# A change to a kernel

A Trainium2 kernel in Tile. Each change is traced through the code before it is run; then its result is given, and at the end why.

## The inputs

From the reference program:

~~~python
D_MODEL = 1024
BATCH = 1
SEQ = 256
DEPTH = 1
MOBA_HEADS = 8
MOBA_HEAD_DIM = 64
MOBA_WIDTH = MOBA_HEADS * MOBA_HEAD_DIM
MOBA_ROT_DIM = MOBA_HEAD_DIM // 4
MOBA_BLOCK = 256
MOBA_TOPK = 3
MOBA_Q_CHUNK = 128
MLA_HEADS = 8
MLA_NOPE = 64
MLA_ROPE = 32
MLA_V = 64
MLA_Q_LORA = 384
MLA_KV_LORA = 256
MLA_WIDTH = MLA_HEADS * MLA_V
MLA_Q_BLOCK = 128
ROPE_THETA = 500000.0
D_FF = 4 * D_MODEL
EPS = 1e-6
IN_WIDTH = 3 * MOBA_WIDTH + MLA_Q_LORA + MLA_KV_LORA + MLA_ROPE + 2 * D_MODEL
D_MIX = D_MODEL
D_A = D_MIX // 2
D_B = D_MIX - D_A
A_GROUPS = 8
A_GROUP_DIM = D_A // A_GROUPS
CHUNK = 128
B_HEADS = 8
HEAD_DIM = D_B // B_HEADS
DILATED_BRANCHES = ((128, 1), (512, 4), (2048, 16))
ROPE_THETA_2 = 10000.0
D_IN = 2 * D_A + 3 * D_B
N_KEYS = 128
N_EXPERTS = N_KEYS * N_KEYS
PEER_HEADS = 8
PEER_TOPK = 16
D_KEY = 256
PEER_TOKEN_BLOCK = 128
_drawn_inputs = setup_inputs
def setup_inputs(seed=0):
    out = dict(first_inputs(seed))
    for name, value in second_inputs(seed + 1).items():
        if name != "x":
            out[name + "_2"] = value
    return out
def setup_inputs(seed=0):
    import zlib
    import numpy as np
    out = dict(_drawn_inputs(seed))
    spreads = {}
    factors = {'b_gate': 8.0,
     'norm1_g_2': 3.334,
     'ln_v_g_2': 18.437,
     'ln_v_b_2': 17.411,
     'b_spatial_2': 18.636,
     'out_norm_a_g_2': 20.526,
     'out_norm_b_g_2': 18.256,
     'norm2_g_2': 14.881,
     'final_norm_g_2': 8.361}
    for name, (base, spread) in spreads.items():
        noise = np.random.default_rng([zlib.crc32(name.encode()), seed]).standard_normal(out[name].shape)
        drawn = base * np.exp(spread * noise) if base else spread * noise
        out[name] = __import__('jax').numpy.asarray(drawn.astype(out[name].dtype))
    for name, factor in factors.items():
        out[name] = (out[name] * factor).astype(out[name].dtype)
    return out
~~~

## The kernel

This version passes the check below. Parts that the changes do not touch are left out, as marked.

~~~python
from contextlib import ExitStack
import numpy as np
import concourse.bass as bass
import concourse.tile as tile
from concourse import mybir
from concourse._compat import with_exitstack
F32 = mybir.dt.float32
F32R = mybir.dt.float32r
I32 = mybir.dt.int32
U32 = mybir.dt.uint32
AF = mybir.ActivationFunctionType
OP = mybir.AluOpType
# ... lines 13 to 15 left out
P = 128
S = 256
TB = 2
D = 1024
KB = 8
EPS = 1e-6
NEG = -1.0e30
LOW = -3.0e38
NE = 16384
# ... lines 25 to 32 stand in the diff
C_I50 = C_FREQ + 24
C_TOK = C_I50 + 50
C_N = C_TOK + 2
STAIR = [(0, 0, 1, 16), (16, 1, 1, 8), (24, 2, 1, 5), (29, 3, 1, 4), (33, 4, 1, 3), (36, 5, 3, 2), (42, 8, 8, 1)]
NCAND = 50
# ... lines 38 to 44 stand in the diff
    for tb in range(TB):
        i = tb * P + np.arange(P)[:, None]
        j = np.arange(S)[None, :]
        n = (np.abs(i - j) <= 64).astype(np.float64) + ((i - j) % 4 == 0) + ((i - j) % 16 == 0)
        c[:, C_DIL + tb * S:C_DIL + (tb + 1) * S] = np.where(n > 0, 8.0 * np.log(np.maximum(n, 1.0)), NEG)
    inv = np.float32(1.0) / (np.float32(10000.0) ** (np.arange(0, 64, 2, dtype=np.float32) / np.float32(64)))
    for tb in range(TB):
        ang = (tb * P + np.arange(P, dtype=np.float32))[:, None] * inv[None, :]
        c[:, C_R2 + tb * 64:C_R2 + tb * 64 + 32] = np.cos(ang)
        c[:, C_R2 + tb * 64 + 32:C_R2 + tb * 64 + 64] = np.sin(ang)
    for o, r in ((0, 16), (8, 32)):
        f = np.float32(500000.0) ** (-np.arange(r // 2, dtype=np.float32) * np.float32(2.0 / r))
        c[:, C_FREQ + o:C_FREQ + o + r // 2] = f
    c[:, C_I50:C_I50 + NCAND] = np.arange(NCAND)
    c[:, C_TOK] = np.arange(P)
    c[:, C_TOK + 1] = P + np.arange(P)
    return c
@with_exitstack
def block_kernel(ctx: ExitStack, tc: tile.TileContext, a, out, dbg=None):
    nc = tc.nc
    vec, act, pe, pool = nc.vector, nc.scalar, nc.tensor, nc.gpsimd
    const = ctx.enter_context(tc.tile_pool(name="const", bufs=1))
    ring = ctx.enter_context(tc.tile_pool(name="ring", bufs=1))
    small = ctx.enter_context(tc.tile_pool(name="small", bufs=4))
    hp = ctx.enter_context(tc.tile_pool(name="hp", bufs=1))
    ps = ctx.enter_context(tc.tile_pool(name="ps", bufs=1, space=PSUM))
    dram = ctx.enter_context(tc.tile_pool(name="dram", bufs=1, space=DRAM))
    xres = dram.tile([P, TB, D], F32, name="xres")
    gd = dram.tile([NE * S, 1], F32, name="gd")
    def dump(name, t):
# ... lines 75 to 85 stand in the diff
        for n in pieces:
# ... lines 87 to 93 stand in the diff
    def mm3(p, xh, xl, yh, yl, first, last):
        pe.matmul(p, xh, yh, start=first, stop=False)
        pe.matmul(p, xh, yl, start=False, stop=False)
        pe.matmul(p, xl, yh, start=False, stop=last)
    def split(p, h, l):
        act.activation(h, p, AF.Copy)
        vec.tensor_tensor(l, p, h.bitcast(F32), op=OP.subtract)
    def acc(shape):
        return ps.tile(shape, F32, name="acc", bufs=4)
    def mid(shape):
# ... lines 104 to 131 stand in the diff
        g = pl.tile([P, n], F32, name=tag, bufs=2 if tag == "gain" else 1)
        ap = a[name]
        act.dma_start(out=g[:, :n], in_=bass.AP(tensor=ap.tensor, offset=ap.offset, ap=[[0, P], [1, n]]))
        return g[:, :n]
    def transpose_split(src, nk, dsth, dstl):
        for k0 in range(0, nk, 4):
            n = min(4, nk - k0)
            p = tps([P, 4, P])
            for k in range(n):
                pe.transpose(p[:, k, :], src[:, (k0 + k) * P:(k0 + k + 1) * P], ident)
# ... lines 142 to 155 stand in the diff
            vec.tensor_tensor(x[:, c], x[:, c], y[:, c], op=OP.add)
    def project(xh, xl, nk, blocks):
        got = []
        for name, u0, units, w, emit in blocks:
            ws = []
            for n, pieces in enumerate(units):
                for (h, l), c in zip(weights(name, u0 + n, pieces), pieces):
                    ws += [(h[:, j:j + w], l[:, j:j + w]) for j in range(0, c, w)]
            got.append((ws, w, emit))
        for tb in range(TB):
            for ws, w, emit in got:
                p = acc([P, 512])
                for k in range(nk):
                    mm3(p[:, :w], xh[:, tb, k, :], xl[:, tb, k, :], *ws[k], k == 0, k == nk - 1)
                emit(tb, p[:, :w])
    def rows_product(xh, xl, name, done):
        ws = [w for u in range(4) for w in weights(name, u)]
        for tb in range(TB):
            pp = [acc([P, 512]) for b in range(2)]
            for k in range(KB):
                for b in range(2):
# ... lines 177 to 194 stand in the diff
        x1, x2 = src[:, :, :half], src[:, :, half:]
        for d, y1, y2, op in ((dst[:, :, :half], x1, x2, OP.subtract), (dst[:, :, half:], x2, x1, OP.add)):
            t = wk.tile([P, 2, 8, 32], F32, name="rope_t", bufs=2)
            ta, tb_ = t[:, 0, :nh, :half], t[:, 1, :nh, :half]
            vec.tensor_tensor(ta, y1, c, op=OP.mult)
            vec.tensor_tensor(tb_, y2, s, op=OP.mult)
            vec.tensor_tensor(d, ta, tb_, op=op)
    def attention(wk, qT, kT, v, nkt, mask, scale, dst, tb):
        nk = nkt * P
        hg = 512 // nk
        po = acc([P, 512])
        sums = small.tile([P, 8], F32, name="at_sum")
        for gi in range(8 // hg):
            heads = [2 * hg * (gi // 2) + gi % 2 + 2 * n for n in range(hg)]
            p = mid([P, hg, nk])
            for n, h in enumerate(heads):
# ... lines 211 to 217 stand in the diff
            vec.tensor_scalar(m[:, :hg], m[:, :hg], -scale, None, op0=OP.mult)
            for n, h in enumerate(heads):
                act.activation(s[:, n, :], s[:, n, :], AF.Exp, bias=m[:, n:n + 1], scale=scale,
                               accum_out=sums[:, h:h + 1])
            pt = tps([P, 4, P])
            for n in range(hg):
                for kt in range(nkt):
                    pe.transpose(pt[:, n * nkt + kt, :], s[:, n, kt * P:(kt + 1) * P], ident)
            st = wk.tile([P, 4, P], F32, name="at_t", bufs=2)
            act.activation(st, pt, AF.Copy)
            for n, h in enumerate(heads):
# ... lines 229 to 231 left out
        rs = small.tile([P, 8], F32, name="at_r")
        vec.reciprocal(rs, sums)
        vec.tensor_tensor(dst.rearrange("p (h d) -> p h d", h=8), po.rearrange("p (h d) -> p h d", h=8),
                          rs.unsqueeze(2).to_broadcast([P, 8, 64]), op=OP.mult)
    def heads_T(src, nblk, width, dst):
        p = tps([P, 4, P])
        for b in range(nblk):
            pe.transpose(p[:width, b, :], src[:, b * width:(b + 1) * width], ident)
        act.activation(dst[:width], p[:width, :nblk, :], AF.Copy)
    def pair(t):
        return lambda h, tb: t[64 * (h % 2):64 * (h % 2) + 64, tb, h // 2, :]
    def gelu(dst, p, wk):
        c = float(np.sqrt(2.0 / np.pi))
        y = wk.tile([P, 512], F32, name="ge_y", bufs=1)
        x = wk.tile([P, 512], F32, name="ge_x", bufs=1)
        act.activation(y, p, AF.Square)
        act.activation(x, p, AF.Copy)
        vec.tensor_scalar(y, y, 0.044715, 1.0, op0=OP.mult, op1=OP.add)
        vec.tensor_tensor(y, y, x, op=OP.mult)
        act.activation(y, y, AF.Tanh, scale=c)
        vec.tensor_scalar(y, y, 0.5, 0.5, op0=OP.mult, op1=OP.add)
        vec.tensor_tensor(dst, y, x, op=OP.mult)
# ... lines 254 to 299 stand in the diff
    ckl = wk.tile([P, TB, 4, P], F32R, name="obl")
    krr = [wk.tile([P, 1, 32], F32, name=f"krr{tb}") for tb in range(TB)]
    qaT = wk.tile([P, TB, 4, P], F32, name="qaT")
    kaT = wk.tile([P, TB, 4, P], F32, name="kaT")
    va = wk.tile([P, TB, 512], F32, name="va")
# ... lines 305 to 307 left out
    def cnat(p):
        c = wk.tile([P, 512], F32, name="cnat", bufs=2)
        if p is not None:
            act.activation(c[:, :p.shape[1]], p, AF.Copy)
# ... lines 312 to 315 left out
    def emit_ckv(tb, p):
        c = cnat(p)
        rope(krr[tb], c[:, 256:288].rearrange("p (h d) -> p h d", h=1), rcos[:, tb, 8:24], rsin[:, tb, 8:24], 1, 16, wk)
        norm_parts(wk, c[:, :256], 256, gkv, ckh[:, tb], ckl[:, tb])
    def emit_rot(dst):
        def emit(tb, p):
            c = cnat(p)
            rope(c.rearrange("p (h d) -> p h d", h=8)[:, :, :16], p.rearrange("p (h d) -> p h d", h=8)[:, :, :16],
                 rcos[:, tb, 0:8], rsin[:, tb, 0:8], 8, 8, wk)
            heads_T(c, 4, P, dst[:, tb])
        return emit
    def emit_va(tb, p):
        act.activation(va[:, tb, :], p, AF.Copy)
    def emit_uq(b):
        def emit(tb, p):
            c = cnat(p)
            rope(c[:, :384].rearrange("p (h d) -> p h d", h=4)[:, :, 64:],
                 p.rearrange("p (h d) -> p h d", h=4)[:, :, 64:], rcos[:, tb, 8:24], rsin[:, tb, 8:24], 4, 16, wk)
            heads_T(c[:, :384], 4, 96, qbT[:, tb, 4 * b:4 * b + 4, :])
        return emit
    def emit_ukv(b):
        def emit(tb, p):
            pv = p.rearrange("p (h d) -> p h d", h=4)
            c = cnat(None)
            cv = c[:, :384].rearrange("p (h d) -> p h d", h=4)
            act.activation(cv[:, :, :64], pv[:, :, :64], AF.Copy)
            vec.tensor_copy(cv[:, :, 64:], krr[tb].to_broadcast([P, 4, 32]))
            vec.tensor_copy(vb[:, tb, b * 256:(b + 1) * 256].rearrange("p (h d) -> p h d", h=4), pv[:, :, 64:])
            heads_T(c[:, :384], 4, 96, kbT[:, tb, 4 * b:4 * b + 4, :])
# ... lines 345 to 350 stand in the diff
    for b in range(2):
        project(ckh, ckl, 2, [("w_ukv", b, [(1024,)], 512, emit_ukv(b))])
        project(cqh, cql, 3, [("w_uq", b, [(768, 384)], 384, emit_uq(b))])
    oah = wk.tile([P, TB, 4, P], F32R, name="oah")
    oal = wk.tile([P, TB, 4, P], F32R, name="oal")
    obh = wk.tile([P, TB, 4, P], F32R, name="obh")
    obl = wk.tile([P, TB, 4, P], F32R, name="obl")
    caus = [cst[:, C_CAUS + 128:C_CAUS + 256], cst[:, C_CAUS:C_CAUS + 256]]
    gates = wk.tile([P, 16, S], F32, name="gates")
    for tb in range(TB):
# ... lines 361 to 363 left out
    for tb in range(TB):
        o = wk.tile([P, 512], F32, name="onat", bufs=2)
        attention(wk, lambda h, t: qbT[:96, t, h, :], lambda h, t: kbT[:96, t, h, :],
                  lambda kt, h: vb[:, kt, h * 64:(h + 1) * 64], tb + 1, caus[tb], 96.0 ** -0.5, o, tb)
        transpose_split(o, 4, obh[:, tb], obl[:, tb])
    def gate_done(u, p):
# ... lines 370 to 376 stand in the diff
        for n in range(2):
            n8 = 2 * u + n
            pp = [mid([P, S]), mid([P, S])]
            for p, oh, ol, base in ((pp[0], oah, oal, 0), (pp[1], obh, obl, 4)):
                for k in range(4):
                    h, l = (w[:, (base + k) * P:(base + k + 1) * P] for w in ws[n])
                    mm3(p, h, l, oh[:, :, k, :], ol[:, :, k, :], k == 0, k == 3)
            ma = wk.tile([P, S], F32, name="ma", bufs=2)
            mb = wk.tile([P, S], F32, name="mb", bufs=2)
            vec.scalar_tensor_tensor(ma, gates[:, n8, :], 1.0, pp[0], op0=OP.add, op1=OP.mult)
            vec.scalar_tensor_tensor(mb, gates[:, 8 + n8, :], 1.0, pp[1], op0=OP.add, op1=OP.mult)
            vec.tensor_tensor(ma, ma, mb, op=OP.add)
            mv = ma.rearrange("p (b t) -> p b t", b=TB)
            act.activation(mh[:, :, n8, :], mv, AF.Copy, scale=0.5)
            vec.scalar_tensor_tensor(ml[:, :, n8, :], mv, 0.5, mh[:, :, n8, :].bitcast(F32), op0=OP.mult, op1=OP.subtract)
    b1.close()
    b1 = ExitStack()
    wk = b1.enter_context(tc.tile_pool(name="wkm", bufs=1))
    extra.append(wk)
    hh, hl = parts(wk)
    gpm = gain_row(wk, "g_post_mix", D)
    gpr = gain_row(wk, "g_pre_mlp", D)
    def mixed(tb, pp):
        residual(wk, x[tb], pp, gpm)
        norm_parts(wk, x[tb], D, gpr, hh[:, tb], hl[:, tb])
    rows_product(mh, ml, "w_out", mixed)
# ... lines 403 to 414 stand in the diff
        act.activation(r, p, AF.Relu)
        vec.tensor_tensor(r, r, r, op=OP.mult)
        mf[u] = (wk.tile([P, 2, S], F32R, name="mfh", bufs=5), wk.tile([P, 2, S], F32R, name="mfl", bufs=5))
        split(r, *mf[u])
    def down(us, pp, done=None):
        ws = {u: weights("w_down", u) for u in us}
        for tt in ([[0], [1]] if len(us) > 1 else [[0, 1]]):
            for u in us:
                for n in range(2):
                    for tb in tt:
                        t = slice(tb * P, (tb + 1) * P)
                        for b in range(2):
                            c = slice(b * 512, (b + 1) * 512)
                            mm3(pp[tb][b], mf[u][0][:, n, t], mf[u][1][:, n, t], ws[u][n][0][:, c], ws[u][n][1][:, c],
                                u + n == 0, u == 15 and n == 1)
            if done:
                done(tt[0], pp[tt[0]])
    hn, hnl = parts()
# ... lines 433 to 444 stand in the diff
            down([u], pp)
    down(range(16 - LAST, 16), pp, mlp_done)
    dump("x2", x)
    extra.clear()
    b1.close()
    hh, hl = hn, hnl
    b2 = ExitStack()
    wk = b2.enter_context(tc.tile_pool(name="wk2", bufs=1))
    extra.append(wk)
# ... lines 454 to 460 left out
    bsp = const.tile([P, 8], F32, name="bsp")
    act.dma_start(out=bsp, in_=a["b_spatial"])
    skey = const.tile([P, 2, P], F32, name="skey")
    act.dma_start(out=skey, in_=a["sub_keys"])
    lng = gain_row(wk, "ln_v_g", 512, tag="lng")
    lnb = gain_row(wk, "ln_v_b", 512, tag="lnb")
    ong = gain_row(xp, "out_norm_g", D)
    gn2 = gain_row(xp, "norm2_g", D)
    def emit_rot2(dst):
        def emit(tb, p):
            c = wk.tile([P, 512], F32, name="cnat", bufs=2)
            o = C_R2 + tb * 64
            rope(c.rearrange("p (h d) -> p h d", h=8), p.rearrange("p (h d) -> p h d", h=8), cst[:, o:o + 32],
                 cst[:, o + 32:o + 64], 8, 32, wk)
            heads_T(c, 4, P, dst[:, tb])
        return emit
    def emit_vd(tb, p):
        act.activation(vd[:, tb, :], p, AF.Copy)
    def emit_ua(tb, p):
        gelu(ua[:, tb, :], p, wk)
    def emit_v(tb, p):
        c = wk.tile([P, 512], F32, name="cnat", bufs=2)
        gelu(c, p, wk)
        st = small.tile([P, 6], F32, name="bn6")
# ... lines 485 to 499 stand in the diff
    project(hh, hl, KB, [("w_in_2", 4, whole, 512, emit_rot2(qT)), ("w_in_2", 6, whole, 512, emit_rot2(kT))])
    project(hh, hl, KB, [("w_in_2", 8, whole, 512, emit_vd)])
    for tb in range(TB):
        o = wk.tile([P, 512], F32, name="onat", bufs=2)
        attention(wk, pair(qT), pair(kT), lambda kt, h: vd[:, kt, h * 64:(h + 1) * 64], 2,
                  cst[:, C_DIL + tb * S:C_DIL + (tb + 1) * S], 0.125, o, tb)
        half_norm(o, tb, 1)
    project(hh, hl, KB, [("w_in_2", 2, whole, 512, emit_v)])
    project(hh, hl, KB, [("w_in_2", 0, whole, 512, emit_ua)])
    for tb in range(TB):
        p = acc([P, 8, 64])
# ... lines 511 to 513 left out
        vec.tensor_tensor(o.rearrange("p (g c) -> p g c", g=8), p, bsp.unsqueeze(2).to_broadcast([P, 8, 64]), op=OP.add)
        vec.tensor_tensor(o, o, ua[:, tb, :], op=OP.mult)
        half_norm(o, tb, 0)
    def mixer_done(tb, pp):
        for b in range(2):
            c = slice(b * 512, (b + 1) * 512)
            vec.tensor_tensor(x[tb][:, c], x[tb][:, c], pp[b], op=OP.add)
        act.dma_start(out=xres[:, tb, :], in_=x[tb])
        norm_parts(wk, x[tb], D, gn2, xnh[:, tb], xnl[:, tb])
    rows_product(mxh, mxl, "w_out_2", mixer_done)
    dump("x3", x)
    extra.clear()
# ... lines 526 to 529 left out
    pq = pqs.enter_context(tc.tile_pool(name="pq", bufs=1))
    scattered = []
    HG = 2
    def best16(vals, idx, src, n):
        w = pq.tile([P, P], F32, name="tk_w", bufs=2)
        vec.max(vals[:, 0:8], src)
        vec.max_index(idx[:, 0:8], vals[:, 0:8], src)
        vec.match_replace(w[:, :n], vals[:, 0:8], src, LOW)
# ... lines 538 to 558 stand in the diff
        vec.tensor_scalar(hf[:, :, 0, :], hi[:, :, 0, :], 128.0, None, op0=OP.mult)
        vec.tensor_copy(hf[:, :, 1, :], hi[:, :, 1, :])
        cand = pq.tile([P, HG, NCAND], F32, name="cand")
        ecand = pq.tile([P, HG, NCAND], F32, name="ecand")
        for dst, src in ((cand, hv), (ecand, hf)):
            for o, i0, r, c in STAIR:
                vec.tensor_tensor(dst[:, :, o:o + r * c].rearrange("p h (r c) -> p h r c", c=c),
                                  src[:, :, 0, i0:i0 + r].unsqueeze(3).to_broadcast([P, HG, r, c]),
                                  src[:, :, 1, 0:c].unsqueeze(2).to_broadcast([P, HG, r, c]), op=OP.add)
            yield
        sc = pq.tile([P, HG, 16], F32, name="sc16")
        pos = pq.tile([P, HG, 16], U32, name="pos")
        posf = pq.tile([P, HG, 16], F32, name="posf")
        ef = pq.tile([P, HG, 16], F32, name="ef")
        junk = pq.tile([P, NCAND], F32, name="ejunk")
        i50 = cst[:, C_I50:C_I50 + NCAND]
        for h in range(HG):
            best16(sc[:, h, :], pos[:, h, :], cand[:, h, :], NCAND)
            yield
        vec.tensor_copy(posf, pos)
        for h in range(HG):
            for k in range(16):
                vec.scalar_tensor_tensor(junk, i50, posf[:, h, k:k + 1], ecand[:, h, :], op0=OP.is_equal,
# ... lines 582 to 590 stand in the diff
        vec.tensor_reduce(gs, gw, axis=AX.X, op=OP.add)
        vec.reciprocal(gs, gs)
        vec.tensor_tensor(gw, gw, gs.unsqueeze(2).to_broadcast([P, HG, 16]), op=OP.mult)
        halves[g, tb] = (lin, gw)
        yield
    def scatter(g):
        for h in range(HG):
            for tb in range(TB):
                lin, gw = halves[g, tb]
                for k in range(16):
                    d = pool.indirect_dma_start(
                        out=gd, out_offset=bass.IndirectOffsetOnAxis(ap=lin[:, h, k:k + 1], axis=0),
                        in_=gw[:, h, k:k + 1], in_offset=None, compute_op=OP.add)
                    key = (tb, g * HG + h)
                    for other, o in scattered:
                        if other == key or other[0] != tb:
                            tc.declare_no_dep(d.ins, o.ins, reason="other rows of the table")
                    scattered.append((key, d))
    def routing(groups):
        for g in groups:
# ... lines 611 to 628 stand in the diff
        for _ in range(2):
            next(later, None)
    for _ in later:
        pass
    pqs.close()
    pv = ctx.enter_context(tc.tile_pool(name="pv", bufs=1))
    gtab = {}
    po = [[acc([P, 512]) for b in range(2)] for tb in range(TB)]
    def v_units(us, done=None):
        ws, wt = {}, {}
        for u in us:
            if u % 2 == 0:
                gtab[u // 2] = pv.tile([P, 4, S], F32, name="gtab", bufs=2)
                pool.dma_start(out=gtab[u // 2], in_=gd[u * 256 * S:(u + 2) * 256 * S].rearrange(
                    "(c p t) o -> p c (t o)", p=P, t=S))
            w = acts.pop(u)
            vec.tensor_tensor(w, w, gtab[u // 2][:, 2 * (u % 2):2 * (u % 2) + 2, :], op=OP.mult)
            wt[u] = (pv.tile([P, 2, S], F32R, name="ah", bufs=3), pv.tile([P, 2, S], F32R, name="al", bufs=3))
            split(w, *wt[u])
            ws[u] = weights("expert_v", u)
        for tt in ([[0], [1]] if len(us) > 1 else [[0, 1]]):
            for u in us:
                for n in range(2):
                    for tb in tt:
                        t = slice(tb * P, (tb + 1) * P)
                        for b in range(2):
                            c = slice(b * 512, (b + 1) * 512)
                            mm3(po[tb][b], wt[u][0][:, n, t], wt[u][1][:, n, t], ws[u][n][0][:, c], ws[u][n][1][:, c],
                                u + n == 0, u == NU - 1 and n == 1)
            if done:
                done(tt[0])
    fin = []
    def finish(tb):
        if not fin:
            fin.extend([hp.tile([P, TB, D], F32, name="hh"), hp.tile([P, D], F32, name="hl"),
                        gain_row(pv, "final_norm_g", D, tag="gfin")])
            act.dma_start(out=fin[0], in_=xres)
        y, z, gfin = fin[0][:, tb, :], fin[1], fin[2]
# ... lines 667 to 673 stand in the diff
            nc.sync.dma_start(out=out[tb * P:(tb + 1) * P, c], in_=y[:, c])
    for u in range(NU - 2):
        v_units([u])
        if u + NACT < NU:
            u_unit(u + NACT)
    v_units([NU - 2, NU - 1], finish)
def _cols(w, blocks, group):
    k = w.shape[0] // P
    r = w.reshape(k, P, w.shape[1])
    us = []
    for n0, n in blocks:
        for g in range(0, k, group):
            us.append(r[g:g + group, :, n0:n0 + n].transpose(1, 0, 2).reshape(P, group * n))
    return np.ascontiguousarray(np.stack(us))
def _station(w):
    k, n = w.shape[0] // P, w.shape[1] // (2 * P)
    return np.ascontiguousarray(w.reshape(k, P, n, 2, P).transpose(2, 1, 3, 0, 4).reshape(n, P, 2 * k * P))
def _rows(w):
    k = w.shape[0] // (2 * P)
# ... lines 693 to 699 stand in the diff
    a["b_spatial"] = np.ascontiguousarray(i["b_spatial_2"][0].T)
    a["sub_keys"] = np.ascontiguousarray(i["sub_keys_2"][0].transpose(2, 0, 1))
    a["w_spatial"] = np.ascontiguousarray(i["w_spatial_2"][0].transpose(2, 0, 1))
    for n in ("g_pre_mix", "g_q_norm", "g_kv_norm", "g_post_mix", "g_pre_mlp", "g_post_mlp"):
        a[n] = i[n].reshape(1, -1)
    for n in ("norm1_g", "ln_v_g", "ln_v_b", "norm2_g", "final_norm_g"):
        a[n] = i[n + "_2"].reshape(1, -1)
    a["out_norm_g"] = np.concatenate([i["out_norm_a_g_2"].reshape(1, -1), i["out_norm_b_g_2"].reshape(1, -1)], axis=1)
    w = i["w_in"][0]
    for n0, n in W1_BLOCKS:
        a[f"w_in_n{n0}"] = _cols(w, [(n0, n)], 4)
    a["w_gate"] = _station(w[:, 2208:])
    a["w_uq"] = _cols(i["w_uq"][0], [(0, 384), (384, 384)], 3)
# ... lines 713 to 723 stand in the diff
    return a
def kernel(**inputs):
    import concourse.bacc as bacc
    from concourse.bass_utils import run_bass_kernel_spmd
    nc = bacc.Bacc("TRN2", target_bir_lowering=False, num_devices=1)
    arrays, aps = {}, {}
    for n, v in layout(inputs).items():
        arrays[f"in_{n}_dram"] = v
        aps[n] = nc.dram_tensor(f"in_{n}_dram", v.shape, mybir.dt.from_np(v.dtype), kind="ExternalInput").ap()
    out = nc.dram_tensor("out_0_dram", (S, D), F32, kind="ExternalOutput").ap()
# ... lines 734 to 736 left out
    return r.results[0]["out_0_dram"].reshape(1, S, D)
~~~

## The check

Each version is built for the chip and then run in the instruction-level simulator with its race detector on. The run must end, and the outputs must be finite and agree with the reference within bounds. A version can fail by a data race, a semaphore race, a deadlock, NaN or inf, wrong values, a read of memory that it has not written, or a refusal by the build. The simulator fills memory that was never written with NaN and refuses most reads of bytes that still belong to an earlier tile. Tile gives a tile its slot at its first write; tiles of one tag take their slots in the order in which the code first writes them, while other ready work may be reordered; a deadlock over slots is found when the kernel is built. The race detector takes semaphore waits and drains, with what follows from them, as order. Queue order serves between TensorE's matmuls and transposes, except in the row-tile case below; on another engine it does not order a compute instruction's write after an earlier compute instruction's read, whatever the distance. It also counts as data races, when nothing orders them, two engines on one PSUM bank and 32-partition quadrant, reads included; two matmuls from different row tiles of one tiling mode into one bank and quadrant; and two Pool instructions in which different Q7 cores both read or both write the same 16 partitions, the cores being counted from each operand's start partition. A wait on an engine's compute instruction covers its earlier compute instructions. Most reads of SBUF or PSUM bytes last written under another tensor's name are refused, padding included.

## Change 1, to the kernel above

~~~diff
--- before.py
+++ after.py
@@ -25,8 +25,7 @@
 NCHUNK = NE // P
 NACT = 50
 UCOLS = 2048
-C_ID = 0
-C_CAUS = C_ID + 128
+C_CAUS = 0
 C_DIL = C_CAUS + 256
 C_R2 = C_DIL + 512
 C_FREQ = C_R2 + 128
@@ -38,7 +37,6 @@
 W1_BLOCKS = [(1536, 384), (1920, 288), (0, 512), (512, 512), (1024, 512)]
 def constants():
     c = np.zeros((P, C_N), np.float32)
-    c[:, C_ID:C_ID + 128] = np.eye(P)
     q = np.arange(P)[:, None]
     k = np.arange(P)[None, :]
     c[:, C_CAUS + 128:C_CAUS + 256] = np.where(k <= q, 0.0, NEG)
@@ -75,11 +73,12 @@
         if dbg and name in dbg:
             for tb in range(TB):
                 act.dma_start(out=dbg[name][:, tb, :], in_=t[tb])
-    extra = []
-    turn = [0]
+    extra, last_raw = [], [None]
+    turn = [0, 0]
+    helpers = [[vec, vec, pool]]
     def weights(name, u, pieces=(1024, 1024)):
         raw = ring.tile([P, UCOLS], F32, name="raw", bufs=3)
-        nc.sync.dma_start(out=raw[:, :sum(pieces)], in_=a[name][u])
+        last_raw[0] = nc.sync.dma_start(out=raw[:, :sum(pieces)], in_=a[name][u])
         turn[0] += 1
         pl = (extra + [ring])[turn[0] % (1 + len(extra))]
         got, c0 = [], 0
@@ -87,7 +86,9 @@
             h = pl.tile([P, 1024], F32R, name="wh", bufs=4)
             l = pl.tile([P, 1024], F32R, name="wl", bufs=4)
             act.activation(h[:, :n], raw[:, c0:c0 + n], AF.Copy)
-            vec.tensor_tensor(l[:, :n], raw[:, c0:c0 + n], h[:, :n].bitcast(F32), op=OP.subtract)
+            turn[1] += 1
+            eng = helpers[0][turn[1] % len(helpers[0])]
+            eng.tensor_tensor(l[:, :n], raw[:, c0:c0 + n], h[:, :n].bitcast(F32), op=OP.subtract)
             got.append((h, l))
             c0 += n
         return got
@@ -104,28 +105,26 @@
         return ps.tile(shape, F32, name="mid", bufs=2)
     def tps(shape):
         return ps.tile(shape, F32, name="tps", bufs=2)
-    def rsqrt_mean(ssq, n):
-        x = small.tile([P, 1], F32, name="rs_x")
-        vec.tensor_scalar(x, ssq, 1.0 / n, EPS, op0=OP.mult, op1=OP.add)
-        i = small.tile([P, 1], I32, name="rs_i")
-        vec.tensor_single_scalar(i, x.bitcast(I32), 1, op=OP.logical_shift_right)
-        y = small.tile([P, 1], F32, name="rs_y")
-        vec.tensor_scalar(y.bitcast(I32), i, -1.0, float(0x5F3759DF), op0=OP.mult, op1=OP.add)
-        t = small.tile([P, 1], F32, name="rs_t")
-        for _ in range(3):
-            vec.scalar_tensor_tensor(t, y, x, y, op0=OP.mult, op1=OP.mult)
-            vec.tensor_scalar(t, t, -0.5, 1.5, op0=OP.mult, op1=OP.add)
-            vec.tensor_tensor(y, y, t, op=OP.mult)
-        return y
-    def sumsq(srcs, junk):
+    def rsqrt(s0, s1=0.0):
+        x, x2, y, t, z = (small.tile([P, 1], F32, name=f"rs_{n}") for n in ("x", "x2", "y", "t", "z"))
+        c = 0.375 * 0.375
+        pool.tensor_scalar(x, s0, EPS, s1, op0=OP.add, op1=OP.add)
+        pool.tensor_scalar(y.bitcast(I32), x.bitcast(I32), -0.5, float(0x5F3759DF), op0=OP.mult, op1=OP.add)
+        pool.tensor_scalar(t, y, x, y, op0=OP.mult, op1=OP.mult)
+        pool.tensor_scalar(t, t, -10.0 / 3.0, t, op0=OP.add, op1=OP.mult)
+        pool.tensor_scalar(y, t, 5.0, y, op0=OP.add, op1=OP.mult)
+        pool.tensor_scalar(x2, x, c, None, op0=OP.mult)
+        pool.tensor_scalar(t, y, x2, y, op0=OP.mult, op1=OP.mult)
+        pool.tensor_scalar(z, y, c, None, op0=OP.mult)
+        pool.tensor_scalar(t, t, -10.0 / 3.0, t, op0=OP.add, op1=OP.mult)
+        pool.tensor_scalar(z, t, 5.0, z, op0=OP.add, op1=OP.mult)
+        return z
+    def rstd(srcs, junk, n):
         s = small.tile([P, 2], F32, name="ssq")
-        for n, src in enumerate(srcs):
-            act.activation(junk[:, n * 512:n * 512 + src.shape[1]], src, AF.Square, accum_out=s[:, n:n + 1])
-        if len(srcs) == 1:
-            return s[:, 0:1]
-        t = small.tile([P, 1], F32, name="ssq1")
-        vec.tensor_tensor(t, s[:, 0:1], s[:, 1:2], op=OP.add)
-        return t
+        for i, src in enumerate(srcs):
+            act.activation(junk[:, i * 512:i * 512 + src.shape[1]], src, AF.Square, scale=float(n) ** -0.5,
+                           accum_out=s[:, i:i + 1])
+        return rsqrt(s[:, 0:1], s[:, 1:2] if len(srcs) > 1 else 0.0)
     def parts(pl=hp):
         return (pl.tile([P, TB, KB, P], F32R, name="hh"), pl.tile([P, TB, KB, P], F32R, name="hl"))
     def gain_row(pl, name, n, tag="gain"):
@@ -142,14 +141,14 @@
             split(p[:, :n, :], dsth[:, k0:k0 + n, :], dstl[:, k0:k0 + n, :])
     def norm_parts(wk, src, n, gain, dsth, dstl):
         y = wk.tile([P, D], F32, name="ny", bufs=2)
-        r = rsqrt_mean(sumsq([src[:, c:min(c + 512, n)] for c in range(0, n, 512)], y), n)
+        r = rstd([src[:, c:min(c + 512, n)] for c in range(0, n, 512)], y, n)
         for c in range(0, n, 512):
             e = min(c + 512, n)
             vec.scalar_tensor_tensor(y[:, c:e], src[:, c:e], r, gain[:, c:e], op0=OP.mult, op1=OP.mult)
             transpose_split(y[:, c:e], (e - c) // P, dsth[:, c // P:e // P, :], dstl[:, c // P:e // P, :])
     def residual(wk, x, pp, gain):
         y = wk.tile([P, D], F32, name="ny", bufs=2)
-        r = rsqrt_mean(sumsq(pp, y), D)
+        r = rstd(pp, y, D)
         for b in range(2):
             c = slice(b * 512, (b + 1) * 512)
             vec.scalar_tensor_tensor(y[:, c], pp[b], r, gain[:, c], op0=OP.mult, op1=OP.mult)
@@ -177,18 +176,14 @@
                     c = slice(b * 512, (b + 1) * 512)
                     mm3(pp[b], xh[:, tb, k, :], xl[:, tb, k, :], ws[k][0][:, c], ws[k][1][:, c], k == 0, k == KB - 1)
             done(tb, pp)
-    def station(name, us, xh, xl, tiles, done):
-        ws = [weights(name, u) for u in us]
-        tt = [t([P, 2, S]) for t in tiles]
-        for t in (range(TB) if len(us) > 1 else [slice(0, TB)]):
-            c = slice(t * P, (t + 1) * P) if len(us) > 1 else slice(0, S)
-            for w, p in zip(ws, tt):
-                for n in range(2):
-                    for k in range(KB):
-                        h, l = (x[:, k * P:(k + 1) * P] for x in w[n])
-                        mm3(p[:, n, c], h, l, xh[:, t, k, :], xl[:, t, k, :], k == 0, k == KB - 1)
-        for u, p in zip(us, tt):
-            done(u, p)
+    def station(name, u, xh, xl, tile_, done):
+        w = weights(name, u)
+        p = tile_([P, 2, S])
+        for n in range(2):
+            for k in range(KB):
+                h, l = (y[:, k * P:(k + 1) * P] for y in w[n])
+                mm3(p[:, n, :], h, l, xh[:, :, k, :], xl[:, :, k, :], k == 0, k == KB - 1)
+        done(u, p)
     def rope(dst, src, cos, sin, nh, half, wk):
         c = cos.unsqueeze(1).to_broadcast([P, nh, half])
         s = sin.unsqueeze(1).to_broadcast([P, nh, half])
@@ -211,7 +206,7 @@
                 q = qT(h, tb)
                 for kt in range(nkt):
                     pe.matmul(p[:, n, kt * P:(kt + 1) * P], q, kT(h, kt), start=True, stop=True)
-            s = wk.tile([P, hg, nk], F32, name="at_s", bufs=2)
+            s = wk.tile([P, hg, nk], F32, name="at_s", bufs=3)
             vec.tensor_tensor(s, p, mask.unsqueeze(1).to_broadcast([P, hg, nk]), op=OP.add)
             m = small.tile([P, 4], F32, name="at_m")
             vec.tensor_reduce(m[:, :hg], s, axis=AX.X, op=OP.max)
@@ -254,46 +249,24 @@
     p1 = ExitStack()
     xp = p1.enter_context(tc.tile_pool(name="xp", bufs=1))
     x = [xp.tile([P, D], F32, name=f"x{tb}") for tb in range(TB)]
-    act.dma_start(out=x[0], in_=a["x"][0])
+    nc.sync.dma_start(out=x[0], in_=a["x"][0])
     g_pre = gain_row(xp, "g_pre_mix", D)
-    cst = const.tile([P, C_N], F32, name="cst")
-    act.dma_start(out=cst, in_=a["consts"])
-    ident = cst[:, C_ID:C_ID + 128]
-    act.dma_start(out=x[1], in_=a["x"][1])
-    post = const.tile([P, TB], I32, name="post")
-    act.dma_start(out=post, in_=a["positions"])
-    bgate = const.tile([P, 16], F32, name="bgate")
-    act.dma_start(out=bgate, in_=a["b_gate"])
+    ident = const.tile([P, P], F32, name="ident")
+    act.dma_start(out=ident, in_=a["ident"])
+    nc.sync.dma_start(out=x[1], in_=a["x"][1])
     b1 = ExitStack()
     wk = b1.enter_context(tc.tile_pool(name="wk1", bufs=1))
     hh, hl = parts()
     for tb in range(TB):
         norm_parts(wk, x[tb], D, g_pre, hh[:, tb], hl[:, tb])
+    cst = const.tile([P, C_N], F32, name="cst")
+    act.dma_start(out=cst, in_=a["consts"])
+    post = const.tile([P, TB], I32, name="post")
+    act.dma_start(out=post, in_=a["positions"])
+    bgate = const.tile([P, 16], F32, name="bgate")
+    act.dma_start(out=bgate, in_=a["b_gate"])
     gq = gain_row(wk, "g_q_norm", 384, tag="gq")
     gkv = gain_row(wk, "g_kv_norm", 256, tag="gkv")
-    posf = const.tile([P, TB], F32, name="posf")
-    vec.tensor_copy(posf, post)
-    rsin = const.tile([P, TB, 24], F32, name="rsin")
-    rcos = const.tile([P, TB, 24], F32, name="rcos")
-    ang = const.tile([P, TB, 24], F32, name="ang")
-    trn = const.tile([P, TB, 24], F32, name="trn")
-    hpi = const.tile([P, 1], F32, name="hpi")
-    vec.memset(hpi, float(np.pi / 2))
-    for tb in range(TB):
-        vec.tensor_scalar(ang[:, tb, :], cst[:, C_FREQ:C_FREQ + 24], posf[:, tb:tb + 1], None, op0=OP.mult)
-    vec.tensor_scalar(trn, ang, float(1.0 / (2.0 * np.pi)), 12582912.0, op0=OP.mult, op1=OP.add)
-    vec.tensor_scalar(trn, trn, -12582912.0, None, op0=OP.add)
-    rest = 2.0 * np.pi
-    for bits in (8, 9, 9, 24):
-        e = 2.0 ** (np.floor(np.log2(abs(rest))) - bits + 1)
-        c = float(np.float32(np.round(rest / e) * e))
-        rest -= c
-        vec.scalar_tensor_tensor(ang, trn, -c, ang, op0=OP.mult, op1=OP.add)
-    vec.tensor_scalar(ang, ang, 3.1415925, -3.1415925, op0=OP.min, op1=OP.max)
-    act.activation(rsin, ang, AF.Sin)
-    act.activation(ang, ang, AF.Abs)
-    act.activation(rcos, ang, AF.Sin, scale=-1.0, bias=hpi)
-    vec.tensor_scalar(bgate, bgate, 0.5, None, op0=OP.mult)
     cqh = wk.tile([P, TB, 4, P], F32R, name="oah")
     cql = wk.tile([P, TB, 4, P], F32R, name="oal")
     ckh = wk.tile([P, TB, 4, P], F32R, name="obh")
@@ -345,6 +318,29 @@
         return emit
     whole = [(1024, 1024)] * 2
     project(hh, hl, KB, [(f"w_in_n{W1_BLOCKS[0][0]}", 0, [(768, 768)] * 2, 384, emit_cq)])
+    posf = const.tile([P, TB], F32, name="posf")
+    vec.tensor_copy(posf, post)
+    rsin = const.tile([P, TB, 24], F32, name="rsin")
+    rcos = const.tile([P, TB, 24], F32, name="rcos")
+    ang = const.tile([P, TB, 24], F32, name="ang")
+    trn = const.tile([P, TB, 24], F32, name="trn")
+    hpi = const.tile([P, 1], F32, name="hpi")
+    vec.memset(hpi, float(np.pi / 2))
+    for tb in range(TB):
+        vec.tensor_scalar(ang[:, tb, :], cst[:, C_FREQ:C_FREQ + 24], posf[:, tb:tb + 1], None, op0=OP.mult)
+    vec.tensor_scalar(trn, ang, float(1.0 / (2.0 * np.pi)), 12582912.0, op0=OP.mult, op1=OP.add)
+    vec.tensor_scalar(trn, trn, -12582912.0, None, op0=OP.add)
+    rest = 2.0 * np.pi
+    for bits in (8, 9, 9, 24):
+        e = 2.0 ** (np.floor(np.log2(abs(rest))) - bits + 1)
+        c = float(np.float32(np.round(rest / e) * e))
+        rest -= c
+        vec.scalar_tensor_tensor(ang, trn, -c, ang, op0=OP.mult, op1=OP.add)
+    vec.tensor_scalar(ang, ang, 3.1415925, -3.1415925, op0=OP.min, op1=OP.max)
+    act.activation(rsin, ang, AF.Sin)
+    act.activation(ang, ang, AF.Abs)
+    act.activation(rcos, ang, AF.Sin, scale=-1.0, bias=hpi)
+    vec.tensor_scalar(bgate, bgate, 0.5, None, op0=OP.mult)
     project(hh, hl, KB, [(f"w_in_n{W1_BLOCKS[1][0]}", 0, [(576, 576)] * 2, 288, emit_ckv)])
     for b, emit in ((2, emit_rot(qaT)), (3, emit_rot(kaT)), (4, emit_va)):
         project(hh, hl, KB, [(f"w_in_n{W1_BLOCKS[b][0]}", 0, whole, 512, emit)])
@@ -370,7 +366,7 @@
         for n in range(2):
             act.activation(gates[:, 2 * u + n, :], p[:, n, :], AF.Tanh, scale=0.5, bias=bgate[:, 2 * u + n:2 * u + n + 1])
     for u in range(8):
-        station("w_gate", [u], hh, hl, [acc], gate_done)
+        station("w_gate", u, hh, hl, acc, gate_done)
     mh, ml = parts()
     for u in range(4):
         ws = weights("w_branch", u)
@@ -403,12 +399,15 @@
     dump("x1", x)
     gpo = gain_row(xp, "g_post_mlp", D)
     g_n1 = gain_row(xp, "norm1_g", D)
-    NZ = 64
+    NZ = 32
     gz = gd.rearrange("(n p f) o -> n p (f o)", p=P, n=NZ)
-    for n in range(NZ):
-        zero = wk.tile([P, NE * S // (P * NZ)], F32, name="zero", bufs=2)
-        pool.memset(zero, 0.0)
-        pool.dma_start(out=gz[n], in_=zero)
+    zero = wk.tile([P, NE * S // (P * NZ)], F32, name="zero")
+    vec.memset(zero, 0.0)
+    def zeros(n0, n1):
+        for n in range(n0, n1):
+            d = nc.sync.dma_start(out=gz[n], in_=zero)
+            tc.add_manual_dep(last_raw[0].ins, d.ins.name, mybir.DependencyInfo(
+                mybir.DependencyClass.NoSync, mybir.DependencyReason.DATA), reason="after the weights")
     mf = {}
     def up_done(u, p):
         r = wk.tile([P, 2, S], F32, name="mr", bufs=2)
@@ -433,12 +432,26 @@
     def mlp_done(tb, pp):
         residual(wk, x[tb], pp, gpo)
         norm_parts(wk, x[tb], D, g_n1, hn[:, tb], hnl[:, tb])
-    station("w_up", [0, 1, 2, 3], hh, hl, [mid, mid, acc, acc], up_done)
+    def up_first(b):
+        mf[2 * b], mf[2 * b + 1] = ([wk.tile([P, 2, S], F32R, name=n, bufs=5) for n in ("mfh", "mfl")] for _ in range(2))
+        def emit(tb, p):
+            t = slice(tb * P, (tb + 1) * P)
+            r = wk.tile([P, 2, S], F32, name="mr", bufs=2).rearrange("p a b -> p (a b)")
+            act.activation(r, p, AF.Relu)
+            vec.tensor_tensor(r, r, r, op=OP.mult)
+            q = tps([P, 4, P])
+            for k in range(4):
+                pe.transpose(q[:, k, :], r[:, k * P:(k + 1) * P], ident)
+            for n in range(2):
+                split(q[:, 2 * n:2 * n + 2, :], mf[2 * b + n][0][:, :, t], mf[2 * b + n][1][:, :, t])
+        return emit
+    project(hh, hl, KB, [("w_up_n", 2 * b, whole, 512, up_first(b)) for b in range(2)])
     pp = None
     LAST = 4
     for u in range(16):
         if u >= 3 and u + 1 < 16:
-            station("w_up", [u + 1], hh, hl, [mid], up_done)
+            station("w_up", u - 3, hh, hl, mid, lambda v, p: up_done(v + 4, p))
+        zeros(2 * u, 2 * u + 2)
         if pp is None:
             pp = [[acc([P, 512]) for b in range(2)] for tb in range(TB)]
         if u < 16 - LAST:
@@ -485,15 +498,15 @@
         mv = small.tile([P, 2], F32, name="bn2")
         vec.bn_stats(st, c)
         vec.bn_aggr(mv, st)
-        r = rsqrt_mean(mv[:, 1:2], 1)
+        r = rsqrt(mv[:, 1:2])
         vec.tensor_scalar(c, c, mv[:, 0:1], r, op0=OP.subtract, op1=OP.mult)
         vec.tensor_tensor(c, c, lng, op=OP.mult)
         vec.tensor_tensor(vn[:, tb, :], c, lnb, op=OP.add)
     mxh, mxl = parts(wk)
     xnh, xnl = parts()
     def half_norm(src, tb, b):
-        y = wk.tile([P, 512], F32, name="hy", bufs=2)
-        r = rsqrt_mean(sumsq([src], y), 512)
+        y = wk.tile([P, D], F32, name="ny", bufs=2)[:, :512]
+        r = rstd([src], y, 512)
         c = slice(b * 512, (b + 1) * 512)
         vec.scalar_tensor_tensor(y, src, r, ong[:, c], op0=OP.mult, op1=OP.mult)
         transpose_split(y, 4, mxh[:, tb, 4 * b:4 * b + 4, :], mxl[:, tb, 4 * b:4 * b + 4, :])
@@ -538,21 +551,35 @@
         vec.max(vals[:, 8:16], w[:, :n])
         vec.max_index(idx[:, 8:16], vals[:, 8:16], w[:, :n])
     halves = {}
-    def query_done(h, p):
+    def scores(h, tb, q):
+        p = tps([P, 2, P])
+        for n in range(2):
+            pe.matmul(p[:, n, :], q[:, n, :], skey[:, n, :], start=True, stop=True)
+        s = pq.tile([P, 2, P], F32, name="sc", bufs=2)
+        act.activation(s, p, AF.Copy)
+        if (h // HG, tb) not in halves:
+            halves[h // HG, tb] = (pq.tile([P, HG, 2, 16], F32, name=f"hv{h // HG}{tb}"),
+                                   pq.tile([P, HG, 2, 16], U32, name=f"hi{h // HG}{tb}"))
+        hv, hi = halves[h // HG, tb]
+        for n in range(2):
+            best16(hv[:, h % HG, n, :], hi[:, h % HG, n, :], s[:, n, :], P)
+    def query_first(b):
+        def emit(tb, p):
+            y = pq.tile([P, 512], F32, name="qn", bufs=2)
+            act.activation(y, p, AF.Copy)
+            t = tps([P, 4, P])
+            for k in range(4):
+                pe.transpose(t[:, k, :], y[:, k * P:(k + 1) * P], ident)
+            q = pq.tile([P, 4, P], F32, name="q", bufs=2)
+            act.activation(q, t, AF.Copy)
+            for n in range(2):
+                scores(2 * b + n, tb, q[:, 2 * n:2 * n + 2, :])
+        return emit
+    def query_done(u, p):
         q = pq.tile([P, 2, S], F32, name="q", bufs=2)
         act.activation(q, p, AF.Copy)
         for tb in range(TB):
-            p = tps([P, 2, P])
-            for n in range(2):
-                pe.matmul(p[:, n, :], q[:, n, tb * P:(tb + 1) * P], skey[:, n, :], start=True, stop=True)
-            s = pq.tile([P, 2, P], F32, name="sc", bufs=2)
-            act.activation(s, p, AF.Copy)
-            if h % HG == 0:
-                halves[h // HG, tb] = (pq.tile([P, HG, 2, 16], F32, name=f"hv{h // HG}{tb}"),
-                                       pq.tile([P, HG, 2, 16], U32, name=f"hi{h // HG}{tb}"))
-            hv, hi = halves[h // HG, tb]
-            for n in range(2):
-                best16(hv[:, h % HG, n, :], hi[:, h % HG, n, :], s[:, n, :], P)
+            scores(u + 4, tb, q[:, :, tb * P:(tb + 1) * P])
     def pairs(g, tb):
         hv, hi = halves[g, tb]
         hf = pq.tile([P, HG, 2, 16], F32, name="hf")
@@ -582,9 +609,9 @@
                                          op1=OP.mult, accum_out=ef[:, h, k:k + 1])
                 if k % 8 == 7:
                     yield
-        lin = pq.tile([P, HG, 16], U32, name="lin", bufs=4)
+        lin = pq.tile([P, HG, 16], U32, name="lin", bufs=8)
         vec.tensor_scalar(lin, ef, float(S), cst[:, C_TOK + tb:C_TOK + tb + 1], op0=OP.mult, op1=OP.add)
-        gw = pq.tile([P, HG, 16], F32, name="gw", bufs=4)
+        gw = pq.tile([P, HG, 16], F32, name="gw", bufs=8)
         vec.tensor_tensor(gw, sc, sc[:, :, 0:1].to_broadcast([P, HG, 16]), op=OP.subtract)
         act.activation(gw, gw, AF.Exp)
         gs = pq.tile([P, HG], F32, name="gs")
@@ -611,18 +638,21 @@
             for tb in range(TB):
                 yield from pairs(g, tb)
             scatter(g)
-    station("w_query", [0, 1], xnh, xnl, [acc, acc], query_done)
-    for _ in routing([0]):
-        pass
-    for h in range(2, 8):
-        station("w_query", [h], xnh, xnl, [mid], query_done)
-    later = routing([1, 2, 3])
+    helpers[0] = [pool]
+    for b in range(2):
+        project(xnh, xnl, KB, [("w_query_n", 2 * b, whole, 512, query_first(b))])
+    later = routing(range(4))
+    for u in range(4):
+        station("w_query", u, xnh, xnl, mid, query_done)
+        for _ in range(4):
+            next(later, None)
+    helpers[0] = [vec]
     acts = {}
     def u_done(u, p):
         acts[u] = pk.tile([P, 2, S], F32, name="acts", bufs=NACT)
         act.activation(acts[u], p, AF.Gelu_apprx_tanh)
     def u_unit(u):
-        station("expert_u", [u], xnh, xnl, [mid], u_done)
+        station("expert_u", u, xnh, xnl, mid, u_done)
     NU = NCHUNK // 2
     for u in range(NACT):
         u_unit(u)
@@ -667,7 +697,7 @@
         for b in range(2):
             c = slice(b * 512, (b + 1) * 512)
             vec.tensor_tensor(y[:, c], y[:, c], po[tb][b], op=OP.add)
-        r = rsqrt_mean(sumsq([y[:, :512], y[:, 512:]], z), D)
+        r = rstd([y[:, :512], y[:, 512:]], z, D)
         for b in range(2):
             c = slice(b * 512, (b + 1) * 512)
             vec.scalar_tensor_tensor(y[:, c], y[:, c], r, gfin[:, c], op0=OP.mult, op1=OP.mult)
@@ -693,7 +723,7 @@
     return np.ascontiguousarray(w.reshape(k, 2, P, w.shape[1]).transpose(0, 2, 1, 3).reshape(k, P, -1))
 def layout(i):
     i = {k: np.asarray(v) for k, v in i.items()}
-    a = {"consts": constants()}
+    a = {"consts": constants(), "ident": np.eye(P, dtype=np.float32)}
     a["x"] = i["x"].reshape(TB, P, D)
     a["positions"] = np.ascontiguousarray(i["positions"].reshape(TB, P).T)
     a["b_gate"] = np.ascontiguousarray(i["b_gate"].reshape(16, P).T)
@@ -713,11 +743,13 @@
     a["w_ukv"] = _cols(i["w_ukv"][0], [(0, 512), (512, 512)], 2)
     a["w_branch"] = _station(np.concatenate([i["w_branch_a"][0], i["w_branch_b"][0]], axis=0))
     a["w_out"] = _rows(i["w_out"][0])
-    a["w_up"] = _station(i["w_up"][0])
+    a["w_up_n"] = _cols(i["w_up"][0], [(0, 512), (512, 512)], 4)
+    a["w_up"] = _station(i["w_up"][0][:, 1024:])
     a["w_down"] = _rows(i["w_down"][0])
     a["w_in_2"] = _cols(i["w_in_2"][0], [(512 * b, 512) for b in range(5)], 4)
     a["w_out_2"] = _rows(i["w_out_2"][0])
-    a["w_query"] = _station(i["w_query_2"][0])
+    a["w_query_n"] = _cols(i["w_query_2"][0], [(0, 512), (512, 512)], 4)
+    a["w_query"] = _station(i["w_query_2"][0][:, 1024:])
     u = i["expert_u_2"][0].reshape(NCHUNK // 2, 2, P, KB, P)
     a["expert_u"] = np.ascontiguousarray(u.transpose(0, 4, 1, 3, 2).reshape(NCHUNK // 2, P, UCOLS))
     a["expert_v"] = _rows(i["expert_v_2"][0])
~~~

### Trace

1. Diff, in order.
- Constants: `C_ID` dropped, `C_CAUS = 0`; identity becomes its own tensor `ident`.
- `weights`: records `last_raw`; the residue `l` goes to `vec` or `pool`.
- `rsqrt`/`rstd` on Pool, tags rs_x, rs_x2, rs_y, rs_t, rs_z, ssq.
- `station`: one unit, one PSUM tile.
- `at_s` bufs 3.
- Prologue: x on the sync queue, `cst`, `post`, `bgate` loaded later, angles computed after the first `project`.
- Zeroing of `gd`: 32 sync DMAs from one tile, with manual edges.
- `up_first`, w_up_n; w_up shifted by 4 units.
- `half_norm` uses tag ny.
- `scores`, `query_first`, w_query_n; lin/gw bufs 8; routing order; layout entries.

2. Constants. C_N = 256+512+128+24+50+2 = 972, and every writer in `constants()` uses the symbolic offsets. `ident` is written by `act.dma_start(out=ident, in_=a["ident"])` before the first `norm_parts`, and `layout` supplies `np.eye(P, dtype=np.float32)`. Does anything read `cst` before its DMA? The first norms use only x, g_pre and ident. The angle block reads it after the load. Closed.

3. `rcos`, `rsin` and the halved `bgate`. They are assigned after the project with `emit_cq`. The printed readers are `emit_ckv`, `emit_rot`, `emit_uq` and `gate_done`, all called later. `emit_cq` itself is left out; its name and the gain gq point to a norm only.

4. `rsqrt` numerics. y0 = bits(0x5F3759DF - bits(x)/2). The fp32 ALU rounds bit patterns near 2^30 to multiples of 64 or so, harmless for a seed. Then t = y0²x and y = y0(t² - 10t/3 + 5), which is 8/3 times the third-order step y0(3t² - 10t + 15)/8. Second pass: x2 = x·0.375², so t = (0.375y)²x is right. z must be 0.375·(0.375y)·poly = c·y·poly, and that is what `z` holds. Seed error 3.4 % goes to about 1e-4, then below fp32 rounding. Finite and accurate.

5. `rstd`: Square with scale n^-0.5 accumulates Σx²/n. With two sources `s1` is the other half, else 0.0. EPS is added once. For `rsqrt(mv[:, 1:2])` the variance gets EPS as before. Values agree.

6. Pool legality. s0, s1, x and y are SBUF [P,1] fp32; no PSUM operand reaches Pool, since the Square reads PSUM on ScalarE. `tensor_scalar(t, t, -10.0 / 3.0, t)` reads t as stream and scalar, one element per partition, output after input. The Trainium skill says consecutive Pool instructions are no barrier between Q7 cores; here every operand starts at partition 0 and each core rereads its own partitions, and Tile traces each dependence as well. In `weights`, raw, h and l are all SBUF. The F32R output on Pool is the same kind of write that VectorE made. Ring slots are guarded by Tile's tracking whichever engine writes `l`.

7. `station`: p[:, 0, :] takes its whole group, then p[:, 1, :] starts. Does the second start spoil the first? The Trainium skill says first_mm clears bits in the bank, not data. Group 0 is complete by then, so nothing is lost. The rhs `xh[:, :, k, :]` is [P,2,128], 256 columns. All four printed calls match the new signature.

8. Zeroing. 4194304/(128·32) = 1024 floats, 4 KiB in one slot, against 2·2 KiB before. `zeros(2 * u, 2 * u + 2)` for u = 0, 7, 15 gives 0-1, 14-15, 30-31, so all 32 pieces are written. They precede `scatter` in the trace and Tile orders both on the DRAM tile `gd`. The manual edge joins two sync DMAs. Could it close a cycle? The zero DMA needs only the memset, and the weight DMA needs only a raw slot, so in either direction no path returns. It is NoSync, so it adds no semaphore.

9. `up_first`. `_cols` with k = 8, group 4 gives 2 units per 512 columns, indices 0,1 for b=0 and 2,3 for b=1. Each is 2048 wide, split (1024,1024), and w=512 gives 8 entries = KB. Weight tiles: 4 calls, 8 wh. `turn[0] % 2` alternates wkm and ring, 4 slots each: exactly 8. No ninth is needed before the project's matmuls, so no slot deadlock.

10. mf slots. Units 0-3 are created up front, first written in the order 0,1,2,3 at tb=0. At tb=1 only column half t is added. bufs=5: u=3 writes mf[4] into the fifth; u=4 writes mf[5] after down(0) freed mf[0]; at u=14 mf[12..15] are live. Both t halves are written before down(0). Transposed block k of b is feature 512b+128k, and unit 2b+n takes k = 2n, 2n+1, matching `_rows` for w_down.

11. Later up units: u=3 calls station index 0 of w[:,1024:] and `up_done(4)`; u=14 calls index 11 and `up_done(15)`. w_up has 4096-1024 = 3072 columns, 12 units. In range.

12. Queries. b=0 yields heads 0,1 and b=1 heads 2,3, with `whole` using 4 wh tiles, which the ring alone holds. Stations u=0..3 yield heads 4..7. `halves[h // HG, tb]` is created once per pair; does the generator overwrite an entry before its scores end? One `pairs` takes 2+2+4+1 = 9 yields. 16 resumes across the four stations stay inside g=0, whose heads 0 and 1 are done. g=1..3 run after all heads. The rest, 72-16 = 56, fit in 50·2 resumes.

13. `q` is [P,4,P] or [P,2,S], both 2 KiB under one tag, and each is wholly written by its activation before the matmuls. `tps` holds t until the copy, then p: two slots suffice. lin and gw have 8 allocations for 8 slots. The `scattered` rule is unchanged: same tb with other heads stays ordered.

14. Space. wk2: at_s adds 2 KiB, hy frees 4 KiB, net smaller. wk1 adds 2 KiB to roughly 197 KiB. Query phase adds qn 4 KiB and lin/gw about 1 KiB: const 6, ring 56, hp 16, small 2, acts 100, pq near 19 give about 199 KiB against 208, provided the left-out pool lines hold nothing large.

15. Weighing. No fault is found. The riskiest new accesses are the shared-order `halves` updates, closed by the count in step 12, and the zero DMAs into `gd`, closed by Tile's order on the tile before `scatter`. The residual doubt is builder treatment of the manual edge, Pool operand forms and unseen space. The forecast is a pass.

Verdict before the run: it passes the check (chance of passing: 82 in 100).

### Result

The version passed the check.

## Why change 1 passed

A near version deadlocked:

~~~text
DeadlockException: Deadlock detected!
Tile wh_5129 (needed by I-5131, InstActivation from kernel.py::88) is waiting for a slot of tag 'wh' (without tag= or offset=, a tile's tag is its name) of pool 'ring' (bufs=4); all of that tag's slots are held by wh_5109, wh_5113, wh_5119, wh_5123.
Tile raw_5562 (needed by I-5563, InstDMACopy from kernel.py::81) is waiting for a slot of tag 'raw' (without tag= or offset=, a tile's tag is its name) of pool 'ring' (bufs=3); all of that tag's slots are held by raw_5127, raw_5137, raw_5427.
[cut]
~~~

From that version to this one:

~~~diff
--- before.py
+++ after.py
@@ -640,5 +640,6 @@
             scatter(g)
     helpers[0] = [pool]
-    project(xnh, xnl, KB, [("w_query_n", 2 * b, whole, 512, query_first(b)) for b in range(2)])
+    for b in range(2):
+        project(xnh, xnl, KB, [("w_query_n", 2 * b, whole, 512, query_first(b))])
     later = routing(range(4))
     for u in range(4):
~~~

The tightest place is the weight supply of the query phase. `project` calls `weights` for every unit of every block before its first matmul. In this phase `extra.clear()` has run, and the message shows wh tiles waiting in pool 'ring', so only ring's `bufs=4` serves.

`whole` is two units of (1024, 1024). One block therefore takes 2·2 = 4 wh and 4 wl tiles, exactly the slots. The line `for b in range(2):` around `project(xnh, xnl, KB, [("w_query_n", 2 * b, whole, 512, query_first(b))])` keeps it at four, and the matmuls of tb=1 release them before the next call.

The near version passed both blocks in one call: eight wh tiles. Its message fits: wh_5109, wh_5113, wh_5119 and wh_5123 are likely block 0's four pieces, and wh_5129 is the fifth. Block 0's tiles are free only after its tb=1 matmuls. Those write an acc tile whose first write comes after block 1's tb=0 acc tile, and that one needs block 1's weights, so the wait closes a cycle. The raw_5562 line likely follows, since raw_5127 and raw_5137 wait to be converted.

The rule (slots at first write, one tag in code order, slot deadlock found at build) comes from the stated check; the message confirms the deadlock. Nothing reached a chip.

The trace in hindsight. Step 12 holds the deciding count: "with `whole` using 4 wh tiles, which the ring alone holds". It is right but brief: it does not say that the fit is exact, nor that both blocks in one call would need eight. Step 15 then named the `halves` entries and the zero DMAs as riskiest, not this line.

Recounted: 9 yields per `pairs`, 72 in all, 56 left after 16, against 100 resumes; C_N = 972; 12 later up units.

Step 3 guessed at the left-out `emit_cq`. Step 14 leaned on left-out pool lines, and its "roughly 197 KiB" cannot be formed from print. The pass settles the build doubts on space, Pool operand forms and the manual edge, but shows nothing about a chip.

To carry over. When a projection is added or merged in a phase where the extra weight pool has been cleared, count blocks × units × pieces requested before the first matmul against the ring's slots, and check whether one block's last use stands behind another block's first.
